# A change to a kernel

A Trainium2 kernel in raw Bass. Each change is traced through the code before it is run; then its result is given, and at the end why.

## The inputs

From the reference program:

~~~python
D_MODEL = 1024
BATCH = 1
SEQ = 256
DEPTH = 2
NSA_HEADS = 8
NSA_KV_GROUPS = 2
NSA_HPG = NSA_HEADS // NSA_KV_GROUPS
NSA_HEAD_DIM = 64
NSA_WIDTH = NSA_HEADS * NSA_HEAD_DIM
NSA_KV_WIDTH = NSA_KV_GROUPS * NSA_HEAD_DIM
NSA_N_KV = 6
CMP_BLOCK = 32
CMP_STRIDE = 16
SEL_BLOCK = 64
SEL_TOP_N = 16
WINDOW = 512
NSA_QBLOCK = 64
POOL_WINDOWS = (2, 4, 8, 16)
POOL_GROUPS = len(POOL_WINDOWS)
POOL_WIDTH = D_MODEL - NSA_WIDTH
POOL_GROUP_DIM = POOL_WIDTH // POOL_GROUPS
A_IN = NSA_WIDTH + NSA_N_KV * NSA_KV_WIDTH + 3 * NSA_HEADS + POOL_WIDTH
GLA_HEADS = 4
GLA_KEY_WIDTH = D_MODEL // 2
GLA_VAL_WIDTH = D_MODEL
GLA_DK = GLA_KEY_WIDTH // GLA_HEADS
GLA_DV = GLA_VAL_WIDTH // GLA_HEADS
GLA_GATE_RANK = 16
GLA_TAU = 16.0
GLA_CHUNK = 64
C_IN = 2 * GLA_KEY_WIDTH + 2 * GLA_VAL_WIDTH + GLA_GATE_RANK
D_FF = 4 * D_MODEL
N_EVEN = (DEPTH + 1) // 2
N_ODD = DEPTH // 2
ALPHA = (2 * DEPTH) ** 0.25
BETA = (8 * DEPTH) ** -0.25
LN_EPS = 1e-5
MASK_VALUE = -1e30
DEPTH_2 = 1
def setup_inputs(seed=0):
    out = dict(first_inputs(seed))
    for name, value in second_inputs(seed + 1).items():
        if name != "x":
            out[name + "_2"] = value
    return out
def setup_inputs(seed=0):
    import zlib
    import numpy as np
    out = dict(_drawn_inputs(seed))
    spreads = {}
    factors = {'a_cmp_pos': 8.0,
     'a_cmp_b1': 21.903,
     'c_gate_b': 5.487,
     'dn_norm_g_2': 2.846,
     'sgu_ln_g_2': 6.026,
     'sgu_ln_b_2': 37.303,
     'spatial_b_2': 2.9,
     'router_group_b_2': 6.204,
     'router_expert_b_2': 32.968,
     'ln2_b_2': 2.858}
    for name, (base, spread) in spreads.items():
        noise = np.random.default_rng([zlib.crc32(name.encode()), seed]).standard_normal(out[name].shape)
        drawn = base * np.exp(spread * noise) if base else spread * noise
        out[name] = __import__('jax').numpy.asarray(drawn.astype(out[name].dtype))
    for name, factor in factors.items():
        out[name] = (out[name] * factor).astype(out[name].dtype)
    return out
~~~

## The kernel

This version passes the check below. Parts that the changes do not touch are left out, as marked.

~~~python
from contextlib import ExitStack
import concourse.bass as bass
from concourse import mybir
ALU = mybir.AluOpType
ACT = mybir.ActivationFunctionType
AX = mybir.AxisListType
F32 = mybir.dt.float32
BF16 = mybir.dt.bfloat16
F32R = mybir.dt.float32r
P = 128
T = 256
TT = T // P
D = 1024
KT = D // P
BANK = 512
PIECE = 2048
# ... lines 17 to 28 left out
GROUPS = 4
PER_GROUP = NEXP // GROUPS
SLOT_TILES = GROUPS + 1
# ... lines 32 to 35 left out
def build(nc, A, out):
    def bc(ap, shape):
        return ap.broadcast_to(shape)
    with ExitStack() as ctx:
        def sb(name, shape, dt=F32):
            return ctx.enter_context(nc.sbuf_tensor(name, shape, dt))
        sems = {}
        def S(name):
            if name not in sems:
                sems[name] = ctx.enter_context(nc.semaphore(name))
            return sems[name]
        PS = ctx.enter_context(nc.psum_tensor("PS", [P, 8, BANK], F32))
# ... lines 48 to 72 left out
        NARROW_PARTS = (slice(0, 320), slice(320, 448))
# ... lines 74 to 80 left out
        slot_no = sb("slot_no", [P, SLOT_TILES * P])
# ... lines 82 to 87 left out
        first = sb("first", [P, 1], mybir.dt.int32)
# ... lines 89 to 136 left out
        a_S = carve(5664, 3, BANK)
        a_T = carve(7200, 3, BANK)
# ... lines 139 to 148 left out
        a_ps = carve(14240, 2, BANK)
        n_v = carve(13400, KT, T)
        f_h = carve(0, 4, BANK)
# ... lines 152 to 178 left out
        s_rn = carve(DB + 6156, 4 * BANK)
# ... lines 180 to 189 left out
        e_P = expert[:, 8192:9472].rearrange("p (t n) -> p t n", t=TT)
# ... lines 191 to 193 left out
        e_PT = expert[:, 12288:13568].rearrange("p (s n) -> p s n", s=SLOT_TILES)
        e_cl = expert[:, 13568:13584].rearrange("p (t a e) -> p t a e", t=TT, a=2)
# ... lines 196 to 199 left out
        e_c = carve(14816, SLOT_TILES, PER_GROUP)
        e_of = carve(14836, 4, GROUPS)
        r_hi, r_lo = (t[:].rearrange("p k n -> p (k n)").rearrange("p (t n) -> p t n", t=TT) for t in (o_hi, o_lo))
        e_hi, e_lo = (t[:, 0:TT] for t in (o_hi, o_lo))
# ... lines 204 to 206 left out
        def cols(pre, src, c0, n, first=0):
            for i in range(n):
                c = c0 + W * i
                chunks.append(((pre, first + i), [((0, P), src[:, c:c + W].rearrange("(k p) n -> p k n", p=P), (KT, W))]))
        def paired(pre, src, c0, n, first=0):
            for i in range(n):
                c, r = c0 + 2 * W * (i // 2), D // 2 * (i % 2)
                chunks.append(((pre, first + i), [((0, P), src[r:r + D // 2, c:c + 2 * W].rearrange("(k p) n -> p k n", p=P), (KT // 2, 2 * W))]))
        def rowsof(pre, src, r0, n, first=0):
            for i in range(n):
                r = r0 + W * i
                chunks.append(((pre, first + i), [((0, P), src[r:r + W, :].rearrange("(k p) n -> p k n", p=P), (2, D))]))
# ... lines 219 to 263 left out
        for e in range(NEXP):
            for h in range(2):
                ks = [(KT // 2 * h, KT // 2)] if (e, h) != (0, 0) else [(0, 2), (2, 2)]
                chunks.append((("gu", 2 * e + h), [(what, (e, k0), (kn, W)) for k0, kn in ks for what in ("gate", "up")]))
# ... lines 268 to 278 left out
        def parity(e, s):
            return s if s < TT else e % 2
# ... lines 281 to 284 left out
        def out_bank(t, half):
            return ((6, 7), (0, 2))[t][half]
# ... lines 287 to 289 left out
        first_expert = [name[0] for name, _ in chunks].index("gu")
# ... lines 291 to 294 left out
        before = []
# ... lines 296 to 301 left out
        for n, (name, parts) in enumerate(chunks):
            count[slots[n]] += 32 if name == ("gu", 0) else 16 * len(parts)
# ... lines 304 to 312 left out
        use, used = {}, [0] * 8
# ... lines 314 to 317 left out
        def claim(pe, name, bank):
            n = used[bank]
            used[bank] += 1
            use[name] = bank, n
            if n:
                pe.wait_ge(S(f"evac{bank}"), n)
            return PS[:, bank, :]
        def close(ins, name, chunk=None):
            bank, n = use[name]
            ins.then_inc(S(f"full{bank}"), 1)
            pieces_for[name] = reached[0]
            filled_by[name] = len(filled)
            if chunk is not None:
                release[chunk] = f"full{bank}", n + 1
        def full(eng, name):
            bank, n = use[name]
            eng.wait_ge(S(f"full{bank}"), n + 1)
            return PS[:, bank, :]
        def evacuated(ins, name):
            ins.then_inc(S(f"evac{use[name][0]}"), 1)
        def read_out(eng, name):
            bank, n = use[name]
# ... lines 340 to 346 left out
        def _(pe):
# ... lines 348 to 367 left out
            def high_products(out, w, x, token, first):
                for i in range(2):
                    a, b = (x[i], w) if token else (w, x[i])
                    mm(out, a, b, start=first and i == 0, stop=False, skip_group_check=True)
            def low_product(out, w, x, token, last):
                a, b = (x[0], w) if token else (w, x[0])
                return mm(out, a, b, start=False, stop=last, skip_group_check=True)
            def products(out, a_hi, a_lo, b_hi, b_lo, first, last):
                mm(out, a_hi, b_hi, start=first, stop=False, skip_group_check=True)
                mm(out, a_hi, b_lo, start=False, stop=False, skip_group_check=True)
                return mm(out, a_lo, b_hi, start=False, stop=last, skip_group_check=True)
            def by_feature(chunk, a_hi=x_hi, a_lo=x_lo, lo=0, hi=8, ready=None):
                n = take_high(chunk)
                wh, wl = colview(w_hi, n), colview(w_lo, n)
                ps = claim(pe, chunk, nxt(lo, hi))
                for m in range(2):
                    for k in range(KT):
                        if m == 0 and k % 2 == 0 and ready is not None:
                            read_out(pe, ready[k // 2])
                        c, o = slice(m * P, (m + 1) * P), slice(m * T, (m + 1) * T)
                        high_products(ps[:, o], wh[:, k, c], (a_hi[:, k, :], a_lo[:, k, :]), False, (m, k) == (0, 0))
                take_low(chunk)
                for m in range(2):
                    for k in range(KT):
                        c, o = slice(m * P, (m + 1) * P), slice(m * T, (m + 1) * T)
                        ins = low_product(ps[:, o], wl[:, k, c], (a_hi[:, k, :],), False, k == KT - 1)
                close(ins, chunk, chunk)
            def by_feature_twice(chunk, banks):
                n = take_high(chunk)
                wh, wl = colview(w_hi, n), colview(w_lo, n)
                turn[0] += 1
                names = [(chunk, m) for m in range(2)]
                for m in range(2):
                    ps = claim(pe, names[m], banks[m])
                    for k in range(KT):
                        mm(ps, wh[:, k, m * P:(m + 1) * P], x_both[:, :, k, :], start=k == 0, stop=False, skip_group_check=True)
                take_low(chunk)
                for m in range(2):
                    for k in range(KT):
                        ins = low_product(PS[:, banks[m], 0:T], wl[:, k, m * P:(m + 1) * P], (x_hi[:, k, :],), False, k == KT - 1)
                    close(ins, names[m], chunk if m else None)
            def very_first(chunk, lo, ready):
                n, reached[0] = part[chunk] % PARTS, part[chunk] + 1
                wh, wl = colview(w_hi, n), colview(w_lo, n)
                ps = claim(pe, chunk, nxt(lo, 8))
                for half in range(2):
                    ks = range(KT // 2 * half, KT // 2 * (half + 1))
                    pe.wait_ge(S("hi_split" if half else "first_hi"), 1)
                    for x_ in (x_hi, x_lo):
                        for m in range(2):
                            for k in ks:
# ... lines 419 to 423 left out
                                c, o = slice(m * P, (m + 1) * P), slice(m * T, (m + 1) * T)
                                mm(ps[:, o], wh[:, k, c], x_[:, k, :], start=x_ is x_hi and (m, k) == (0, 0), stop=False, skip_group_check=True)
                    pe.wait_ge(S("pieces_split" if half else "first_lo"), 1)
                    for m in range(2):
                        for k in ks:
                            c, o = slice(m * P, (m + 1) * P), slice(m * T, (m + 1) * T)
                            ins = low_product(ps[:, o], wl[:, k, c], (x_hi[:, k, :],), False, k == KT - 1)
                close(ins, chunk, chunk)
            def triples(chunk, bank, token=False):
                n = take_high(chunk)
                wh, wl = colview(w_hi, n), colview(w_lo, n)
                ps = claim(pe, chunk, bank)
                issued = 0
                for low in range(2):
                    if low:
                        take_low(chunk)
                    w_ = wl if low else wh
                    for m in range(2):
                        for k in range(KT):
                            c, o = slice(m * P, (m + 1) * P), slice(m * T, (m + 1) * T)
                            for i, x_ in enumerate((x_hi,) if low else (x_hi, x_lo)):
                                a, b = (x_[:, k, c], w_[:, k, :]) if token else (w_[:, k, c], x_[:, k, :])
                                ins = mm(ps[:, o], a, b, start=(low, m, k, i) == (0, 0, 0, 0), stop=bool(low) and k == KT - 1, skip_group_check=True)
# ... lines 447 to 452 left out
            def with_norm(chunk, bank, l):
                n = take(chunk)
                wh, wl = colview(w_hi, n), colview(w_lo, n)
                ps = claim(pe, chunk, bank)
                def high(m, b):
# ... lines 458 to 462 left out
                    for k in range(4 * b, 4 * b + 4):
                        if direct and k == 4 * b + 2:
                            pe.wait_ge(S("x_hi_vector"), 3 * l + 2 * m + b + (m == 0))
                        for i, w in enumerate((wh, wl)):
                            mm(ps[:, m * T:(m + 1) * T], x_hi[:, k, m * P:(m + 1) * P], w[:, k, :],
                               start=(m, k, i) == (0, 0, 0), stop=False, skip_group_check=True)
                def low(m, b):
                    pe.wait_ge(S("x_split"), 4 * (l + 1) + 2 * m + b + 1)
                    for k in range(4 * b, 4 * b + 4):
                        ins = mm(ps[:, m * T:(m + 1) * T], x_lo[:, k, m * P:(m + 1) * P], wh[:, k, :],
                                 start=False, stop=k == KT - 1, skip_group_check=True)
# ... lines 474 to 484 left out
            def pair_with_norm(pre, i, l):
# ... lines 486 to 488 left out
                def part(t, b, x_, w, first=False, last=False):
                    for k in range(KT // 2):
                        if x_ is x_hi and k == 2 and (t, b) != (0, 1):
                            pe.wait_ge(S("x_hi_vector"), 3 * l + 2 * t + b + (t == 0))
                        ins = mm(ps[t], x_[:, KT // 2 * b + k, t * P:(t + 1) * P], w[:, k, :], start=first and k == 0,
                                 stop=last and k == KT // 2 - 1, skip_group_check=True)
# ... lines 495 to 503 left out
                wh, wl = (w[:, n, :].rearrange("p (k n) -> p k n", k=KT // 2) for w in (w_hi, w_lo))
                rounded(0, 0)
                part(0, 0, x_hi, wh, first=True)
                part(0, 0, x_hi, wl)
                low(0, 0, wh)
# ... lines 509 to 515 left out
                part(1, 0, x_hi, wh, first=True)
                part(1, 0, x_hi, wl)
                spent(low(1, 0, wh), names[0])
# ... lines 519 to 522 left out
                for t in range(TT):
                    close(part(t, 1, x_hi, wl_, last=True), names[t], names[1] if t else None)
                    filled.append(names[t])
            def pair(pre, i, banks):
                names, ps, issued = ((pre, i), (pre, i + 1)), [None, None], 0
                for half in range(2):
                    n = take_high(names[half])
                    wh, wl = (w[:, n, :].rearrange("p (k n) -> p k n", k=KT // 2) for w in (w_hi, w_lo))
                    for j in range(2):
                        if half == 0:
                            ps[j] = claim(pe, names[j], banks[j])
                        for low in range(2):
                            if low and j == 0:
                                take_low(names[half])
                            for m in range(2):
                                c, o = slice((2 * j + m) * P, (2 * j + m + 1) * P), slice(m * T, (m + 1) * T)
                                for k in range(KT // 2):
                                    last = k == KT // 2 - 1
                                    for h, x_ in enumerate((x_hi,) if low else (x_hi, x_lo)):
                                        ins = mm(ps[j][:, o], (wl if low else wh)[:, k, c], x_[:, KT // 2 * half + k, :],
                                                 start=(half, low, m, k, h) == (0, 0, 0, 0, 0), stop=(half, low) == (1, 1) and last, skip_group_check=True)
                                        issued += 1
                                        if (low, m) == (1, 1) and last:
# ... lines 546 to 552 left out
            def token_pair(pre, i, banks, a_hi=x_hi, a_lo=x_lo, ready=None):
                names, ps, issued = ((pre, i), (pre, i + 1)), [None, None], 0
                for half in range(2):
                    n = take_high(names[half])
                    wh, wl = (w[:, n, :].rearrange("p (k n) -> p k n", k=KT // 2) for w in (w_hi, w_lo))
                    for j in range(2):
                        if half == 0:
                            ps[j] = claim(pe, names[j], banks[j])
                        c = slice(j * P, (j + 1) * P)
                        for low in range(2):
                            if low and j == 0:
                                take_low(names[half])
                            for k in range(KT // 2):
                                if (low, j) == (0, 0) and k % 2 == 0 and ready is not None:
                                    read_out(pe, ready[(KT // 2 * half + k) // 2])
                                last = low == 1 and k == KT // 2 - 1
                                for h, a_ in enumerate((a_hi,) if low else (a_hi, a_lo)):
                                    ins = mm(ps[j], a_[:, KT // 2 * half + k, c], (wl if low else wh)[:, k, :],
                                             start=(half, low, k, h) == (0, 0, 0, 0), stop=half == 1 and last, skip_group_check=True)
                                    issued += 1
                                    if last:
# ... lines 574 to 587 left out
            def by_token(chunk, lo=0, hi=8):
                n = take_high(chunk)
                wh, wl = colview(w_hi, n), colview(w_lo, n)
                ps = claim(pe, chunk, nxt(lo, hi))
                for t in range(TT):
                    for k in range(KT):
                        c = slice(t * P, (t + 1) * P)
                        high_products(ps[:, t * W:(t + 1) * W], wh[:, k, :], (x_hi[:, k, c], x_lo[:, k, c]), True, (t, k) == (0, 0))
                take_low(chunk)
                for t in range(TT):
                    for k in range(KT):
                        c = slice(t * P, (t + 1) * P)
                        ins = low_product(ps[:, t * W:(t + 1) * W], wl[:, k, :], (x_hi[:, k, c],), True, k == KT - 1)
                close(ins, chunk, chunk)
            def row_products(n, k0, t, half, first, last):
                wh, wl = rowview(w_hi, n), rowview(w_lo, n)
                for k in range(2):
                    c, b = slice(t * P, (t + 1) * P), slice(half * BANK, (half + 1) * BANK)
                    ins = products(PS[:, 2 * t + half, :], o_hi[:, k0 + k, c], o_lo[:, k0 + k, c], wh[:, k, b], wl[:, k, b],
                                   first and k == 0, last and k == 1)
                return ins
            def by_rows(chunk, k0, pre, first):
                n = take_high(chunk)
                wh, wl = rowview(w_hi, n), rowview(w_lo, n)
                for low in range(2):
                    if low:
                        take_low(chunk)
                    for t in range(TT):
                        for half in range(2):
                            if first and not low:
                                claim(pe, (pre, t, half), 2 * t + half)
                            for k in range(2):
                                c, b, out = slice(t * P, (t + 1) * P), slice(half * BANK, (half + 1) * BANK), PS[:, 2 * t + half, :]
                                if low:
                                    ins = low_product(out, wl[:, k, b], (o_hi[:, k0 + k, c],), True, False)
                                else:
                                    high_products(out, wh[:, k, b], (o_hi[:, k0 + k, c], o_lo[:, k0 + k, c]), True, first and k == 0)
# ... lines 625 to 655 left out
            def with_x(ps, name):
                pe.wait_ge(S("narrow_split"), 1 if name == "wga" else 2)
                o, n = NARROW[name]
                for k in range(KT):
                    c = slice(o + k * n, o + k * n + ps.shape[0])
                    ins = products(ps, n_hi[:, c], n_lo[:, c], x_hi[:, k, :], x_lo[:, k, :], k == 0, k == KT - 1)
# ... lines 662 to 724 left out
                            spent(ins, ("sout", i))
                    close(ins, ("m4", 1, half), ("sout", 3) if half else None)
            def gathered(out, r, k, slots, first):
                for t in range(TT):
                    ins = mm(out, r[:, t, k * P:(k + 1) * P], e_P[:, t, slots], start=first and t == 0, stop=t == TT - 1, skip_group_check=True)
                return ins
            def gate_up(e, half):
                if (e, half) == (0, 0):
                    n = part[("gu", 0)] % PARTS
                    pe.wait_ge(S("first_high"), 1)
                else:
                    n = take_high(("gu", 2 * e + half))
                wh, wl = (w[:, n, :].rearrange("p (u k n) -> p k u n", u=2, k=KT // 2) for w in (w_hi, w_lo))
                tiles = tiles_of(e)
                todo = [(low, s) for low in range(2) for s in tiles] if e == 0 else [(low, s) for s in tiles for low in range(2)]
                for low, s in todo:
                    if low:
                        ps = PS[:, use[("gu", e, s)][0], :]
                        if s == tiles[0]:
                            take_low(("gu", 2 * e + half))
                    else:
                        ps = PS[:, use[("gu", e, s)][0], :] if half else claim(pe, ("gu", e, s), parity(e, s))
                    ps = ps.rearrange("p (u n) -> p u n", u=2)
                    xh, xl = slot_x(x_hi, xs_hi, s), slot_x(x_lo, xs_lo, s)
                    for k in range(KT // 2):
                        x = tuple(t[:, KT // 2 * half + k, :] for t in (xh, xl))
                        if (e, s, low) == (0, 0, 0) and k % 2 == 0:
                            for what in ("x0h", "x0l"):
                                read_out(pe, (what, KT // 4 * half + k // 2))
                            if (half, k) == (0, 2):
                                take_high(("gu", 0))
                        if low:
                            ins = low_product(ps, wl[:, k], x, True, half == 1 and k == KT // 2 - 1)
                        else:
                            high_products(ps, wh[:, k], x, True, (half, k) == (0, 0))
                    if low and half:
                        close(ins, ("gu", e, s), ("gu", 2 * e + 1) if s == tiles[-1] else None)
                    elif low and s == tiles[-1]:
                        spent(ins, ("gu", 2 * e))
                    yield
            def rest_gathered(k):
                for i, (what, r) in enumerate((("xsh", r_hi), ("xsl", r_lo))):
                    ps = claim(pe, (what, k), 4 + 2 * (k % 2) + i)
                    close(gathered(ps[:, 0:3 * P], r, k, slice(T, SLOT_TILES * P), True), (what, k))
            def placement_turned(j):
                ps = claim(pe, ("PT", j), 2 + (j + 1) % 2)
                for i in range(2 * j, min(2 * j + 2, SLOT_TILES)):
                    for t in range(TT):
                        o = (i - 2 * j) * T + t * P
                        ins = nc.tensor.transpose(ps[:, o:o + P], e_P[:, t, i * P:(i + 1) * P].bitcast(F32), ident[:])
                close(ins, ("PT", j))
            def hidden_spread(e, s):
                read_out(pe, ("gu", e, s))
                ps = claim(pe, ("hT", e, s), 2 + parity(e, s))
# ... lines 779 to 792 stand in the diff
                    ps = claim(pe, ("hT", e, s), 2 + parity(e, s))
                    for k in range(2):
                        ins = nc.tensor.transpose(ps[:, k * P:(k + 1) * P], e_h[:, parity(e, s), k * P:(k + 1) * P], ident[:])
                    close(ins, ("hT", e, s))
            def expert_down(e):
                n = take_high(("ed", e))
                wh, wl = rowview(w_hi, n), rowview(w_lo, n)
                i, j = e // PER_GROUP, e % PER_GROUP
                for s in tiles_of(e):
                    read_out(pe, ("hT", e, s))
                    c = slice(parity(e, s) * P, parity(e, s) * P + P)
                    def part_of(low, half):
                        b, out = slice(half * BANK, (half + 1) * BANK), PS[:, y_bank(s, half), :]
                        for k in range(2):
                            h_hi, h_lo = e_hi[:, k, c], e_lo[:, k, c]
                            if low:
                                ins = low_product(out, wl[:, k, b], (h_hi,), True, e in last_of and k == 1)
                            else:
                                high_products(out, wh[:, k, b], (h_hi, h_lo), True, j == 0 and k == 0)
                        if low and e in last_of:
                            close(ins, ("y", s, half), ("ed", e) if half and s else None)
                        elif (low, half) == (1, 1) and s:
# ... lines 815 to 824 left out
            def spread(t, tiles, first=False, last=False, halves=(0, 1)):
                for half in halves:
                    if first:
                        claim(pe, ("m5", t, half), out_bank(t, half))
                    out = PS[:, out_bank(t, half), :]
                    for s in tiles:
                        read_out(pe, ("y", s, half))
                        for i, y in enumerate(e_y[s]):
                            ins = mm(out, e_PT[:, s, t * P:(t + 1) * P], y[:, half * BANK:(half + 1) * BANK],
                                     start=first and (s, i) == (tiles[0], 0), stop=last and (s, i) == (tiles[-1], 1), skip_group_check=True)
                    if last:
                        close(ins, ("m5", t, half), ("ed", NEXP - 1) if (t, half) == (1, 1) else None)
# ... lines 837 to 841 left out
            for t in range(TT):
                pe.wait_ge(S(f"x_in{t}"), 16)
                for j in range(4):
                    for k in (2 * j, 2 * j + 1):
                        o = (k - 2 * j) * T + t * P
                        ins = nc.tensor.transpose(PS[:, j, o:o + P], xt[:, t, k * P:(k + 1) * P], ident[:])
# ... lines 848 to 868 left out
            cmp_used.extend(use["ac1"])
# ... lines 870 to 875 left out
            for g in range(2):
                mm(ps[g * 64:g * 64 + 64, 0:15], w2c[:, 0, :], a_g1[:, g * 15:g * 15 + 15], start=True, stop=True, skip_group_check=True)
            for g in range(2):
                ins = mm(ps[:, P + g * 64:P + g * 64 + 64], a_g1v[:, g].rearrange("p i c -> p (i c)"), w2c[:, 1, :], start=True, stop=True, skip_group_check=True)
# ... lines 880 to 898 left out
            def scores(u):
# ... lines 900 to 903 left out
                mm(ps.rearrange("p (h k) -> p h k", h=nh)[:, :, t * P:nk], identb[:], maskb[:].unsqueeze(1).broadcast_to([P, nh, P]),
                   start=True, stop=False, skip_group_check=True)
                for i in range(nh):
                    head = (h * nh + i)
                    ins = mm(ps[:, i * nk:(i + 1) * nk], a_q[:, head, t * P:(t + 1) * P], a_kk[:, g, a, 0:nk],
                             start=False, stop=True, skip_group_check=True)
# ... lines 910 to 920 left out
            def values(u, n):
# ... lines 922 to 924 left out
                for kb in range(1 + t):
                    o = h * nh * P
                    ins = mm(PS[:, t, o:o + nh * P], a_v2[kb][:, a, 64 * g:64 * g + P],
                             a_T[:, n % 3, kb * nh * P:(kb + 1) * nh * P], start=False, stop=(kb == t), skip_group_check=True)
# ... lines 929 to 941 left out
            for t in range(TT):
                claim(pe, ("o", t), t)
                for g in range(2):
                    for i in range(4):
                        mm(PS[:, t, i * P:(i + 1) * P], a_vc2[:, i, 64 * g:64 * g + P], a_pcT[:, g, t, :],
                           start=(g + i == 0), stop=False, skip_group_check=True)
# ... lines 948 to 1025 left out
            for j in range(2):
                ps = claim(pe, ("gu", j), nxt())
                for h in (2 * j, 2 * j + 1):
                    ins = mm(ps[:, (h - 2 * j) * T:(h - 2 * j + 1) * T], c_k2[:, h, :], c_v[:, 0, h * T:(h + 1) * T], start=True, stop=True)
                close(ins, ("gu", j))
# ... lines 1031 to 1033 left out
            for j in range(2):
                read_out(pe, ("gu", j))
            for h in range(4):
                ps = claim(pe, ("go", h), nxt())
                for e in range(2):
                    for t in range(TT):
                        ins = mm(ps[:, e * T + t * P:e * T + (t + 1) * P], c_v[:, t, h * T + e * P:h * T + (e + 1) * P], c_at[:, t, h, :],
                                 start=(t == 0), stop=(t == 0), skip_group_check=True)
                    ins = mm(ps[:, e * T + P:(e + 1) * T], c_S[:, h, e * P:(e + 1) * P], c_q3[:, h, :], start=False, stop=True, skip_group_check=True)
# ... lines 1043 to 1269 left out
            def kept_busy(n):
                for _ in range(n):
                    mm(PS[:, 5, :].rearrange("p (a b) -> p a b", a=4), identb[:], maskb[:].unsqueeze(1).broadcast_to([P, 4, P]), start=True, stop=True)
# ... lines 1273 to 1281 left out
            mm(ps[:, 0:12].rearrange("p (a g) -> p a g", a=3)[:, 0:2], onesb[:], start_of[:].unsqueeze(1).broadcast_to([P, TT, GROUPS]),
               start=True, stop=False, skip_group_check=True)
            pe.wait_ge(S("routed"), 1)
            mm(ps[:, 0:4], trib[:], in_group[:, 0], start=False, stop=True, skip_group_check=True)
            for o in (4, 8):
                mm(ps[:, o:o + 4], onesb[:], in_group[:, 0], start=False, stop=False, skip_group_check=True)
            pe.wait_ge(S("routed"), 2)
            for o, last in ((4, trib), (8, onesb)):
                ins = mm(ps[:, o:o + 4], last[:], in_group[:, 1], start=False, stop=True, skip_group_check=True)
            close(ins, "rank")
            kept_busy(9)
            pe.wait_ge(S("placed"), 1)
            pe.wait_ge(S("r_hi"), TT)
            for what, r, banks in (("x0h", r_hi, (6, 7, 2, 3)), ("x0l", r_lo, (4, 5, 6, 7))):
                if r is r_lo:
                    pe.wait_ge(S("r_split"), TT)
                for j in range(4):
                    ps = claim(pe, (what, j), banks[j])
                    for k in (2 * j, 2 * j + 1):
                        ins = gathered(ps[:, (k - 2 * j) * T:(k - 2 * j + 1) * T], r, k, slice(0, T), k == 2 * j)
# ... lines 1302 to 1317 stand in the diff
            placement_turned(0)
            placement_turned(1)
            expert_down(0)
            placement_turned(2)
            for e in range(2, NEXP):
                if e == PER_GROUP:
                    for what in ("xsh", "xsl"):
                        read_out(pe, (what, KT - 1))
                advance(gate_up(e, 0))
                hidden_turned(e - 1)
                advance(gate_up(e, 1))
                expert_down(e - 1)
                if e == NEXP - 3:
# ... lines 1331 to 1341 stand in the diff
            steps = [0]
            def after(ins):
                steps[0] += 1
                ins.then_inc(S("vec_step"), 1)
                ve.wait_ge(S("vec_step"), steps[0])
            pieces = [0]
            def split_ahead(n, ahead=PARTS - 1):
                while pieces[0] < min(n + ahead, len(split)):
                    m = pieces[0]
                    pieces[0] += 1
                    ve.wait_ge(S("hi_split"), m + 1)
                    v.tensor_tensor(w_lo[:, m % PARTS], ring_at(index[split[m]]), w_hi[:, m % PARTS].bitcast(F32), ALU.subtract)\
                        .then_inc(S("pieces_split"), 1)
            def bank(name, ahead=PARTS - 1):
                split_ahead(pieces_for[name], ahead)
                return full(ve, name)
            def read(name, ahead=PARTS - 1):
                split_ahead(pieces_for[name], ahead)
                read_out(ve, name)
# ... lines 1361 to 1366 left out
            def moments(l, t, alpha, halves=(0, 1), ahead=1):
                if l:
                    ve.wait_ge(S("xt_ready"), TT * (l - 1) + t + 1)
                for n in halves:
                    ps = bank((f"m{l}", t, n), ahead)
                    r, x = res[:, t, n * BANK:(n + 1) * BANK], xt[:, t, n * BANK:(n + 1) * BANK]
                    evacuated(v.scalar_tensor_tensor(r, x, alpha, ps, ALU.mult, ALU.add), (f"m{l}", t, n))
                    read((f"m{l}", t, n), ahead)
                    ins = v.bn_stats(st[:, 16 * t + 6 * n:16 * t + 6 * n + 6], r)
                after(ins)
                if n == 0:
                    return
                v.bn_aggr(st[:, 16 * t + 12:16 * t + 14], st[:, 16 * t:16 * t + 12]).then_inc(S("variance"), 1)
            def normalize(t):
                ve.wait_ge(S("deviation"), n_norm[0] * TT + t + 1)
                after(v.reciprocal(st[:, 16 * t + 15:16 * t + 16], st[:, 16 * t + 14:16 * t + 15]))
                for n in range(2):
                    r = res[:, t, n * BANK:(n + 1) * BANK]
                    v.tensor_scalar(r, r, st[:, 16 * t + 12:16 * t + 13], st[:, 16 * t + 15:16 * t + 16], ALU.subtract, ALU.mult).then_inc(S("normed"), 1)
            def low_half(l, t, b):
# ... lines 1387 to 1391 left out
                ks, ts = slice(4 * b, 4 * b + 4), slice(t * P, (t + 1) * P)
                v.tensor_tensor(x_lo[:, ks, ts], n_v[:, ks, ts], x_hi[:, ks, ts].bitcast(F32), ALU.subtract).then_inc(S("x_split"), 1)
            def affine_half(l, t, b):
                ps = bank((f"nT{l}", t, b, 1), 0 if t else 1)
                ks, ts = slice(4 * b + 2, 4 * b + 4), slice(t * P, (t + 1) * P)
# ... lines 1397 to 1399 left out
                evacuated(ins, (f"nT{l}", t, b, 1))
                if (t, b) != (0, 1):
                    read_out(ve, (f"nT{l}", t, b, 1))
                    v.tensor_copy(x_hi[:, ks, ts], n_v[:, ks, ts]).then_inc(S("x_hi_vector"), 1)
            def last_norm(l, alpha):
                ve.wait_ge(S("affine"), 32 * 7)
                def half(ap, t, n):
                    return ap[:, t, n * BANK:(n + 1) * BANK]
                def centred(t):
                    ve.wait_ge(S("variance"), n_norm[0] * TT + t + 1)
                    for n in range(2):
                        r = half(res, t, n)
                        v.scalar_tensor_tensor(r, r, st[:, 16 * t + 12:16 * t + 13], half(gb, 0, n), ALU.subtract, ALU.mult).then_inc(S("centred"), 1)
                def scaled(t):
                    ve.wait_ge(S("deviation"), n_norm[0] * TT + t + 1)
                    after(v.reciprocal(st[:, 16 * t + 15:16 * t + 16], st[:, 16 * t + 14:16 * t + 15]))
                    for n in range(2):
                        ve.wait_ge(S("centred"), 2 * t + n + 1)
                        v.scalar_tensor_tensor(half(xt, t, n), half(res, t, n), st[:, 16 * t + 15:16 * t + 16], half(gb, 1, n), ALU.mult, ALU.add)\
# ... lines 1419 to 1427 stand in the diff
                moments(l, 0, alpha)
                normalize(0)
                moments(l, 1, alpha, (0,))
                affine_half(l, 0, 0)
                affine_half(l, 0, 1)
                moments(l, 1, alpha, (1,))
                low_half(l, 0, 0)
                normalize(1)
                n_norm[0] += 1
                low_half(l, 0, 1)
                affine_half(l, 1, 0)
                affine_half(l, 1, 1)
                low_half(l, 1, 0)
                low_half(l, 1, 1)
            n_norm = [0]
            v.memset(rows, 0.0).then_inc(S("rows_zero"), 1)
            v.memset(ones[:], 1.0)
            v.memset(cst[:, 0:1], LN_EPS)
            v.memset(cst[:, 1:2], NORM_EPS)
# ... lines 1447 to 1460 left out
            halves = [slice(h * PIECE // 2, (h + 1) * PIECE // 2) for h in range(2)]
            ve.wait_ge(S("first_weights"), 16)
            v.tensor_copy(w_hi[:, 0, halves[0]], ring[:, 0, halves[0]]).then_inc(S("first_hi"), 1)
            for h in range(2):
# ... lines 1465 to 1469 left out
                v.tensor_tensor(w_lo[:, 0, halves[h]], ring[:, 0, halves[h]], w_hi[:, 0, halves[h]].bitcast(F32), ALU.subtract)\
# ... lines 1471 to 1558 left out
            for t in range(TT):
                ve.wait_ge(S("attn_hi"), t + 1)
                ps = bank(("o", t)).rearrange("p (i q) -> p i q", i=4)
                c = slice(t * P, (t + 1) * P)
# ... lines 1563 to 1610 left out
            for t in range(TT):
                read(("gb", t))
                ts = slice(t * P, (t + 1) * P)
# ... lines 1614 to 1634 left out
            for j in range(2):
                ps = bank(("gu", j))
                evacuated(v.tensor_copy(flat(c_S[:, 2 * j:2 * j + 2]), ps), ("gu", j))
# ... lines 1638 to 1672 left out
            def gated(hb):
# ... lines 1674 to 1679 left out
                for j in range(2):
# ... lines 1681 to 1683 left out
                    v.tensor_tensor(o, o, s_rn[:, j * BANK:(j + 1) * BANK], ALU.mult).then_inc(S("dn_gated"), 1)
# ... lines 1685 to 1696 left out
            for hb in range(2):
                hs = slice(4 * hb, 4 * hb + 4)
# ... lines 1699 to 1705 left out
                def convolve(n):
# ... lines 1707 to 1711 left out
                    first = (n // 2) * 8 + 4 * hb + 2 * (n % 2)
                    for tap in range(3, -1, -1):
                        for m in range(2):
                            o, x = s_acc[:, n % 2, m], s_raw[:, n % 2, m, tap:tap + T]
                            wt = cw[:, tap * 24 + first + m:tap * 24 + first + m + 1]
# ... lines 1717 to 1729 left out
                for n in range(4):
                    ve.wait_ge(S("qk_rnorm"), 4 * hb + n + 1)
                    x = flat((s_q if n < 2 else s_k)[:, 2 * (n % 2):2 * (n % 2) + 2])
                    v.scalar_tensor_tensor(x, x, float(P) ** -0.5 if n < 2 else 1.0, s_rn[:, n * BANK:(n + 1) * BANK],
# ... lines 1734 to 1786 left out
            for t in range(TT):
                ve.wait_ge(S("v_gelu"), 4)
                for i in range(2):
                    ins = v.bn_stats(st[:, 16 * t + 6 * i:16 * t + 6 * i + 6], u_v[:, t, i * BANK:(i + 1) * BANK])
# ... lines 1791 to 1823 left out
            for i in range(4):
# ... lines 1825 to 1830 left out
                if i % 2:
                    for j in (i - 1, i):
                        ps = bank(("yT", j)).rearrange("p (k t) -> p k t", k=4)
                        ve.wait_ge(S("y_hi"), j + 1)
                        ks, ts = slice(4 * (j // 2), 4 * (j // 2) + 4), slice(j % 2 * P, (j % 2 + 1) * P)
# ... lines 1836 to 1842 left out
            def centred(t):
                ve.wait_ge(S("variance"), n_norm[0] * TT + t + 1)
                for n in range(2):
                    b = slice(n * BANK, (n + 1) * BANK)
                    v.scalar_tensor_tensor(xt[:, t, b], res[:, t, b], st[:, 16 * t + 12:16 * t + 13], gb[:, 0, b], ALU.subtract, ALU.mult)\
                        .then_inc(S("r_centred"), 1)
            def scaled(t):
                ve.wait_ge(S("deviation"), n_norm[0] * TT + t + 1)
                after(v.reciprocal(st[:, 16 * t + 15:16 * t + 16], st[:, 16 * t + 14:16 * t + 15]))
                for n in range(2):
                    ve.wait_ge(S("r_centred"), 2 * t + n + 1)
                    x = xt[:, t, n * BANK:(n + 1) * BANK]
                    ins = v.scalar_tensor_tensor(x, x, st[:, 16 * t + 15:16 * t + 16], gb[:, 1, n * BANK:(n + 1) * BANK], ALU.mult, ALU.add)
# ... lines 1856 to 1869 left out
            moments(4, 0, ALPHA2, ahead=0)
            centred(0)
            scaled(0)
            moments(4, 1, ALPHA2, (0,), 0)
            group_of(0)
            moments(4, 1, ALPHA2, (1,), 0)
# ... lines 1876 to 1899 left out
            v.tensor_reduce(first[:], largest, AX.X, ALU.max).then_inc(S("first_known"), 1)
# ... lines 1901 to 1906 left out
            def placed(slots):
                for t in range(TT):
                    ins = v.tensor_scalar(e_P[:, t, slots], slot_no[:, slots], sm(4)[:, t, 0:1], None, ALU.is_equal)
                ins.then_inc(S("placed"), 1)
            placed(slice(0, T))
            low_rows(0)
            low_rows(1)
            placed(slice(T, SLOT_TILES * P))
            for j in range(4):
                evacuated(v.tensor_copy(flat(x_lo[:, 2 * j:2 * j + 2]), full(ve, ("x0l", j))), ("x0l", j))
            split_ahead(part[("gu", 0)] + 1, 0)
# ... lines 1918 to 1923 left out
            split_ahead(part[("gu", 1)] + 1, 0)
# ... lines 1925 to 1931 left out
            after(v.tensor_copy(e_cl[:, :, 0], sm(8)))
            v.tensor_tensor(e_cl[:, :, 1], sm(8), e_cl[:, :, 0].bitcast(F32), ALU.subtract).then_inc(S("combined"), 1)
            split_ahead(part[("gu", 2)] + 1, 0)
            ps = full(ve, "ct")[:, 0:8 * SLOT_TILES].rearrange("p (s a e) -> p s a e", s=SLOT_TILES, a=2)
            after(v.tensor_copy(e_c, ps[:, :, 0]))
            evacuated(v.tensor_tensor(e_c, e_c, ps[:, :, 1], ALU.add), "ct")
            read_out(ve, "ct")
            def hidden(e):
                for s in tiles_of(e):
                    ps = bank(("gu", e, s))
                    ve.wait_ge(S("expert_silu"), h_count(e, s))
                    evacuated(v.scalar_tensor_tensor(e_h[:, parity(e, s)], ps[:, W:], e_c[:, s, e % PER_GROUP:e % PER_GROUP + 1],
                                                     e_sg[:, parity(e, s)], ALU.mult, ALU.mult), ("gu", e, s))
            def hidden_low(e):
                for s in tiles_of(e):
                    ps = bank(("hT", e, s))[:, 0:T].rearrange("p (k n) -> p k n", k=2)
                    ve.wait_ge(S("expert_hi"), h_count(e, s))
                    c = slice(parity(e, s) * P, parity(e, s) * P + P)
                    evacuated(v.tensor_tensor(e_lo[:, :, c], ps, e_hi[:, :, c].bitcast(F32), ALU.subtract), ("hT", e, s))
            def rows_low(e):
                for s in tiles_of(e):
                    for half in range(2):
                        b = slice(half * BANK, (half + 1) * BANK)
# ... lines 1955 to 1960 left out
            def spread_low(e):
                ps = bank(("hT", e, SLOT_TILES - 1)).rearrange("p (k n) -> p k n", k=2)
                ve.wait_ge(S("expert_hi"), h_count(e, SLOT_TILES - 1))
                evacuated(v.tensor_tensor(e_lo, ps, e_hi.bitcast(F32), ALU.subtract), ("hT", e, SLOT_TILES - 1))
# ... lines 1965 to 1978 left out
        def _(act):
# ... lines 1980 to 2020 left out
            def layer_norm(l, last=False):
# ... lines 2022 to 2024 left out
                if not last:
# ... lines 2026 to 2033 left out
                if not last:
# ... lines 2035 to 2043 left out
            half = slice(PIECE // 2, PIECE)
# ... lines 2045 to 2108 left out
            for j in range(2):
                ps = bank(("ap", j))
                for g in (2 * j, 2 * j + 1):
                    o = slice((g - 2 * j) * T, (g - 2 * j + 1) * T)
# ... lines 2113 to 2129 left out
            for t in range(TT):
                copy(("gv", t), c_v[:, t, 0:BANK])
# ... lines 2132 to 2147 left out
            for t in range(TT):
                copy(("gv", 2 + t), c_v[:, t, BANK:])
# ... lines 2150 to 2174 left out
            def keep_filled(name):
                while kept[0] < filled_by[name]:
# ... lines 2177 to 2179 left out
                    if what == "uv" and i >= 6:
                        copy(chunk, u_v[:, i % 2, BANK:])
# ... lines 2182 to 2198 left out
            def rnorm(what, hb, N, scale, out):
                def r(m):
                    return s_rn[:, m * BANK:(m + 1) * BANK]
# ... lines 2202 to 2217 left out
            for t in range(TT):
                copy(("uv", 4 + t), u_v[:, t, 0:BANK])
# ... lines 2220 to 2303 left out
            for i in range(4):
                read(("uv", 4 + i))
                g = u_v[:, i % 2, i // 2 * BANK:(i // 2 + 1) * BANK]
                a(g, g, ACT.Gelu).then_inc(S("v_gelu"), 1)
            def u_half(i):
                copy(("uv", i), u_u[:, i % 2, i // 2 * BANK:(i // 2 + 1) * BANK], func=ACT.Gelu)
# ... lines 2310 to 2363 left out
            m = part[("gu", 0)]
            sem, value = landed[("gu", 0)]
            w_first, r_first = (w.rearrange("p (u k n) -> p u k n", u=2, n=W) for w in (w_hi[:, m % PARTS], ring_at(index[("gu", 0)])))
# ... lines 2367 to 2372 left out
            split_ahead(part[("gu", 1)] + 1, 0)
# ... lines 2374 to 2376 left out
            split_ahead(part[("gu", 2)] + 1, 0)
            def gate(e):
                for s in tiles_of(e):
                    ps = bank(("gu", e, s))
                    a(e_sg[:, parity(e, s)], ps[:, 0:W], ACT.Silu).then_inc(S("expert_silu"), 1)
            def hidden_high(e):
                for s in tiles_of(e):
                    ps = bank(("hT", e, s))[:, 0:T].rearrange("p (k n) -> p k n", k=2)
                    c = slice(parity(e, s) * P, parity(e, s) * P + P)
                    a(e_hi[:, :, c], ps, ACT.Copy).then_inc(S("expert_hi"), 1)
            def rows_high(e):
                for s in tiles_of(e):
                    for half in range(2):
                        ps = bank(("y", s, half))
                        a(e_y[s][0][:, half * BANK:(half + 1) * BANK], ps, ACT.Copy).then_inc(S("expert_rows"), 1)
# ... lines 2392 to 2394 left out
            def placement_out(j):
                ps = bank(("PT", j))
                n = min(2, SLOT_TILES - 2 * j)
                evacuated(a(flat(e_PT[:, 2 * j:2 * j + n]), ps[:, 0:n * T], ACT.Copy), ("PT", j))
# ... lines 2399 to 2410 left out
            ps = bank(("hT", NEXP - 1, SLOT_TILES - 1)).rearrange("p (k n) -> p k n", k=2)
            a(e_hi, ps, ACT.Copy).then_inc(S("expert_hi"), 1)
            rows_high(NEXP - 2)
            layer_norm(5, last=True)
        @block.gpsimd
        def _(pool):
# ... lines 2417 to 2450 left out
            gp.iota(slot_no[:].bitcast(mybir.dt.int32), pattern=[[1, SLOT_TILES * P]], base=1, channel_multiplier=0)
# ... lines 2452 to 2526 left out
            read_out(pool, ("gu", 1, 1))
            load_affine(6)
        @block.sync
        def _(sp):
# ... lines 2531 to 2580 left out
            for n, (name, parts) in enumerate(chunks):
# ... lines 2582 to 2595 left out
                if name[0] in ("gu", "ed"):
                    if first_group is None:
                        sp.wait_ge(S("first_known"), 1)
                        first_group = sp.value_load(first[0:1, 0:1], min_val=0, max_val=GROUPS - 1)
# ... lines 2600 to 2611 left out
            for i in range(2 * TT):
                t, c = i // 2, slice(i % 2 * BANK, (i % 2 + 1) * BANK)
# ... lines 2614 to 2635 left out
~~~

## The check

Each version is built for the chip and then run in the instruction-level simulator with its race detector on. The run must end, and the outputs must be finite and agree with the reference within bounds. A version can fail by a data race, a semaphore race, a deadlock, NaN or inf, wrong values, a read of memory that it has not written, or a refusal by the build. The simulator fills memory that was never written with NaN and refuses most reads of bytes that still belong to an earlier tile.

## Change 1, to the kernel above

~~~diff
--- before.py
+++ after.py
@@ -779,14 +779,13 @@
                 for k in range(2):
                     ins = mm(ps[:, k * T:(k + 1) * T], e_h[:, parity(e, s), k * P:(k + 1) * P], e_PT[:, s].bitcast(F32), start=True, stop=True)
                 close(ins, ("hT", e, s))
-            def last_down(t):
+            def last_down(t, half):
                 n = take(("ed", NEXP - 1))
                 wh, wl = rowview(w_hi, n), rowview(w_lo, n)
                 read_out(pe, ("hT", NEXP - 1, SLOT_TILES - 1))
-                for half in range(2):
-                    for k in range(2):
-                        b, c = slice(half * BANK, (half + 1) * BANK), slice(t * P, (t + 1) * P)
-                        products(PS[:, out_bank(t, half), :], e_hi[:, k, c], e_lo[:, k, c], wh[:, k, b], wl[:, k, b], False, False)
+                for k in range(2):
+                    b, c = slice(half * BANK, (half + 1) * BANK), slice(t * P, (t + 1) * P)
+                    products(PS[:, out_bank(t, half), :], e_hi[:, k, c], e_lo[:, k, c], wh[:, k, b], wl[:, k, b], False, False)
             def hidden_turned(e):
                 for s in tiles_of(e):
                     read_out(pe, ("gu", e, s))
@@ -1302,16 +1301,19 @@
                     close(ins, (what, j))
             for half in range(2):
                 advance(gate_up(0, half))
-            pe.wait_ge(S("combined"), 1)
-            ps = claim(pe, "ct", 2)
-            for s in range(SLOT_TILES):
-                for t in range(TT):
-                    ins = mm(ps[:, 8 * s:8 * s + 8], e_P[:, t, s * P:(s + 1) * P],
-                             e_cl[:, t].rearrange("p a e -> p (a e)"), start=(s, t) == (0, 0), stop=t == TT - 1, skip_group_check=True)
-            close(ins, "ct")
+            def combination_by_slot():
+                pe.wait_ge(S("combined"), 1)
+                ps = claim(pe, "ct", 2)
+                for s in range(SLOT_TILES):
+                    for t in range(TT):
+                        ins = mm(ps[:, 8 * s:8 * s + 8], e_P[:, t, s * P:(s + 1) * P],
+                                 e_cl[:, t].rearrange("p a e -> p (a e)"), start=(s, t) == (0, 0), stop=t == TT - 1, skip_group_check=True)
+                close(ins, "ct")
             pe.wait_ge(S("placed"), 2)
             for half in range(2):
                 for i, _ in enumerate(gate_up(1, half)):
+                    if (half, i) == (0, 1):
+                        combination_by_slot()
                     rest_gathered(KT // 2 * half + i)
                 if half == 0:
                     hidden_turned(0)
@@ -1331,11 +1333,12 @@
                     spread(0, range(SLOT_TILES - 1), first=True)
             hidden_spread(NEXP - 1, SLOT_TILES - 1)
             spread(1, range(SLOT_TILES - 1), first=True, halves=(0,))
-            last_down(0)
-            spread(0, (SLOT_TILES - 1,), last=True)
-            spread(1, range(SLOT_TILES - 1), first=True, halves=(1,))
-            last_down(1)
-            spread(1, (SLOT_TILES - 1,), last=True)
+            for t in range(TT):
+                for half in range(2):
+                    last_down(t, half)
+                    spread(t, (SLOT_TILES - 1,), last=True, halves=(half,))
+                if t == 0:
+                    spread(1, range(SLOT_TILES - 1), first=True, halves=(1,))
         @block.vector
         def _(ve):
             v = nc.vector
@@ -1419,9 +1422,8 @@
                             .then_inc(S("xt_ready"), 1)
                 moments(l, 0, alpha)
                 centred(0)
-                moments(l, 1, alpha, (0,))
                 scaled(0)
-                moments(l, 1, alpha, (1,))
+                moments(l, 1, alpha)
                 centred(1)
                 scaled(1)
             def layer_norm(l, alpha):
~~~

### Trace

1. The diff, hunk by hunk.
 - `last_down(t, half)`: the inner loop over `half` goes, and one call issues products into `out_bank(t, half)` only. It reads `e_hi`, `e_lo` and the ("ed", NEXP-1) weights.
 - The "ct" block becomes `combination_by_slot()`: wait on `combined`, claim of bank 2, ten matmuls from `e_P` and `e_cl`, close on `full2`. It is called inside the loop over `gate_up(1, 0)` at `(half, i) == (0, 1)`.
 - The tail: per `(t, half)` a `last_down`, then `spread` of tile 4 with `last=True`. The first spread for t=1, half 1 now follows both closes of t=0. Banks are 6, 7, 0, 2.
 - `last_norm`: `scaled(0)` comes before both halves of `moments(l, 1, alpha)`. Buffers are `st`, `res`, `xt`, `gb`; semaphores are `m5` full/evac, `centred`, `deviation`, `variance`.

2. `last_down`. Over four calls, banks 6, 7, 0, 2 each receive 2 x 3 matmuls with `first=False`. Each needs its group already started. Banks 6 and 7 are started by `spread(0, range(SLOT_TILES - 1), first=True)`, bank 0 by `halves=(0,)`, and bank 2 by `halves=(1,)` after t=0. The last stands before `last_down(1, 1)` in the new loop, since `t == 0` is handled before t=1 begins. `take` is now called four times for one chunk instead of twice; its body is left out. The accumulation order within each bank is first spread, down, last spread, as before.

3. Tail closes. `spread(t, (4,), last=True, halves=(half,))` closes `("m5", t, half)` and, only for `(1, 1)`, passes `("ed", NEXP - 1)`. That release stays on the final matmul group, after all four `last_down` calls. Does the claim of bank 2 for ("m5",1,1) move past another claim of bank 2? Between its old and new places stand only calls that claim nothing (`first` is False), so its use number is unchanged.

4. `last_norm`. `scaled(0)` waits for `deviation` of t=0, which needs `variance` of t=0, incremented by `bn_aggr` in `moments(l, 0, alpha)`, already issued. Nothing in `scaled(0)` needs `res` for t=1. The `st` columns 0..15 and 16..31 are disjoint between the two tokens. `centred` values 1 and 2 come from `centred(0)`, before `scaled(0)` waits for them. This closes on the printed waits, as far as the ScalarE side, partly left out, gives `deviation` for t=0 without needing t=1.

5. Where does "ct" now stand in PE order? `gate_up` is a generator. `enumerate(gate_up(1, half))` runs its body up to the first `yield` before the loop body runs with i=0. For e=1, `todo = [(low, s) for s in tiles for low in range(2)]`. The loop uses `rest_gathered(KT // 2 * half + i)` with KT = 8; for k to cover 0..7 with four yields per half, `tiles_of(1)` has two tiles. `tiles_of` itself is left out, but `SLOT_TILES = GROUPS + 1`, `e_hi` addressing by `parity`, and `(e, s, low) == (0, 0, 0)` in the e=0 case agree with tiles 0 and 1. New PE order for half 0:
 - step (low 0, s 0): `take_high(("gu", 2))`, `claim(pe, ("gu", 1, 0), parity(1, 0))`, high products, yield;
 - `rest_gathered(0)`;
 - step (low 1, s 0): `take_low(("gu", 2))`, low products, yield;
 - `combination_by_slot()`, then `rest_gathered(1)`.

6. Weight pieces first: does `take_low(("gu", 2))` need something behind VectorE's "ct" wait? VectorE issues `split_ahead(part[("gu", 2)] + 1, 0)` before `full(ve, "ct")`, so that piece is split in time. ScalarE also has `split_ahead(part[("gu", 2)] + 1, 0)` before `gate`. This closes.

7. Now the bank claims that moved ahead of "ct". `rest_gathered(0)` claims banks 4 and 5, last held by ("x0l", 0) and ("x0l", 1). VectorE copies those out in `for j in range(4): evacuated(v.tensor_copy(...), ("x0l", j))`, ahead of `combined`. This closes.

8. The claim in step (low 0, s 0): `parity(e, s)` returns `s if s < TT`, so ("gu", 1, 0) goes to bank 0. In `gate_up(0, 0)` the same expression put ("gu", 0, 0) in bank 0. `claim` does `if n: pe.wait_ge(S(f"evac{bank}"), n)`, where n counts all earlier uses of bank 0, ("gu", 0, 0) being the newest. Each use gets one `evacuated` increment, so PE needs the increment for ("gu", 0, 0) before it can start expert 1.

9. Who gives that increment? The ScalarE reader `gate(e)` ends with `.then_inc(S("expert_silu"), 1)` and does not call `evacuated`. The printed call for this name is in VectorE's `hidden(e)`:
 `evacuated(v.scalar_tensor_tensor(e_h[:, parity(e, s)], ps[:, W:], e_c[:, s, ...], e_sg[...]), ("gu", e, s))`.
 `hidden` is defined, and so can be called, only after these VectorE lines:
 `ps = full(ve, "ct")...`, `after(v.tensor_copy(e_c, ps[:, :, 0]))`, `evacuated(..., "ct")`, `read_out(ve, "ct")`.
 It also reads `e_c`, which those lines produce. `full` is `eng.wait_ge(S("full2"), n + 1)` on the VectorE queue.

10. Could that wait be met early? With bank 2 used by ("x0h", 2) and then "ct", n + 1 counts the close of "ct", one `then_inc` per use. The next claimant of bank 2, ("hT", 0, 0), comes from `hidden_turned(0)` after half 0, further down the same PE queue. No other increment of `full2` can fill the count. VectorE takes instructions in order, which the Trainium skill states as strict FIFO for that engine, so `hidden(0)` cannot pass the wait.

11. The cycle, with the engines run by hand:
 - PE finishes `gate_up(0, 0)` and `gate_up(0, 1)`, closing ("gu", 0, 0) and ("gu", 0, 1).
 - PE passes `placed >= 2`, then stops at `evac0 >= n`, where n includes ("gu", 0, 0).
 - ScalarE runs `gate(0)` and raises `expert_silu`.
 - VectorE raises `combined`, splits piece ("gu", 2), then stops at `full2` for "ct".
 - "ct" is closed by PE two yields past its own stop.
 In the earlier order the "ct" matmuls stood before `gate_up(1, 0)`, so VectorE could go on to `hidden(0)`. Moving the block below the claim removes that.

12. Does the cycle depend on tile numbering? It needs the first tile of expert 1 to share a bank with one of expert 0. With s < TT the bank is s for both experts, and two tiles per expert in group 0 are what the four yields require. If a tile s >= TT were present, its bank would still be 0 or 1 by `e % 2`, both last filled by expert 0, and hence evacuated only by `hidden(0)`.

13. Weighing. The tail and `last_norm` show no fault in the printed lines. The move of "ct" makes PE wait on `evac0` for VectorE's `hidden(0)`, while VectorE waits on `full2` for a close that PE issues later. No timing avoids this, and nothing before it on the path misreads data. The forecast is a deadlock at the claim of ("gu", 1, 0).

Verdict before the run: it deadlocks (chance of passing: 3 in 100).

### Result

The version deadlocked.

~~~text
DeadlockException: Deadlock detected!
simulate(): machine quiescent with 45 timeline(s) still parked — deadlock:
  core 0 I-10993: parked on SemWait { wait: SyncWait { sync_type: semaphore, id: 119, ant_name: Some("full4"), wait_mode: sem_ge_imm, wait_value: Some(68), wait_reg: None }, receive_overhead_ns: 8 }
  core 0 I-11518: parked on SemWait { wait: SyncWait { sync_type: semaphore, id: 110, ant_name: Some("evac1"), wait_mode: sem_ge_imm, wait_value: Some(37), wait_reg: None }, receive_overhead_ns: 8 }
  core 0 I-11892: parked on SemWait { wait: SyncWait { sync_type: semaphore, id: 115, ant_name: Some("pieces_split"), wait_mode: sem_ge_imm, wait_value: Some(139), wait_reg: None }, receive_overhead_ns: 0 }
  core 0 I-6423: parked on SemWait { wait: SyncWait { sync_type: semaphore, id: 109, ant_name: Some("evac0"), wait_mode: sem_ge_imm, wait_value: Some(41), wait_reg: None }, receive_overhead_ns: 29 }
[cut]
~~~

## Trying a fix

Steps 8 to 11 found this fault. The wait for `evac0` at 41 is likely PE's claim of ("gu", 1, 0), and `full4` at 68 likely ("xsh", 0), which `rest_gathered(0)` closes later. The message is cut before any `full2` line. "ct" must close before that claim.

~~~diff
--- before.py
+++ after.py
@@ -1311,8 +1311,7 @@
                 close(ins, "ct")
             pe.wait_ge(S("placed"), 2)
+            combination_by_slot()
             for half in range(2):
                 for i, _ in enumerate(gate_up(1, half)):
-                    if (half, i) == (0, 1):
-                        combination_by_slot()
                     rest_gathered(KT // 2 * half + i)
                 if half == 0:
~~~

"ct" now closes before the claim of ("gu", 1, 0), so VectorE can pass `full2`, run `hidden(0)` and raise `evac0`. `combined` needs only VectorE work that precedes its wait for "ct", and bank 2 keeps its order of users. The remaining risk lies in what the deadlock hid: four calls of `take` for one chunk, and `scaled(0)` raising `xt_ready` before token 1's first wait. Both look ordered in the printed lines, so a pass is likely. Chance of passing: 80 in 100.

The patched version passed the check.

The run confirms the cure in the simulator; the patched version was not run on a chip. The moved call, its overlap with expert 1, is given up. "`combined` needs only VectorE work" is false: VectorE first waits at `full(ve, ("x0l", j))` for PE. "Both look ordered in the printed lines" goes too far: the body of `take` and the other increments of `xt_ready` are left out, so that part rested on lines not shown. "`"ct"` must close before that claim" holds while expert 1 shares expert 0's banks; other banks for expert 1 are another place to mend. The tail and `last_norm` were not tested alone.

## Why change 1 failed

The rule comes from `claim`: a claim on PE's queue waits for every earlier use of its bank to be evacuated, so what that evacuation needs from PE must be issued before the claim. Closing "ct" before `gate_up(1, 0)` protected these lines before the change.

A chip would hang too (not run): the Trainium skill, "Debugging Trainium Hangs", names an unsatisfiable set of semaphore waits.

The trace in hindsight. The forecast was right; steps 8 to 11 decided it. Two side steps describe a move that the diff does not make. Step 1 says the first spread for t=1, half 1 "now follows both closes of t=0"; it did before too, after `last_down(0)` and `spread(0, (SLOT_TILES - 1,), last=True)`. Step 3 speaks of "its old and new places", but its place relative to them did not change. Step 1's semaphore list for `last_norm` also leaves out `xt_ready`, which `scaled` raises and `moments` waits on when `l` is not 0. These counts hold: ten "ct" matmuls, banks 6, 7, 0, 2, and "ct" two yields past the stop.

Step 5's two tiles rest on an inference, since `tiles_of` is left out; step 2's `take` and step 4's ScalarE side are left out as well. The calls of `gate` and `hidden` are also not printed. The patched version keeps the tail and `last_norm` and passed, which settles the doubts of steps 2 and 4 for the simulator.

To carry over. When a block of matmuls is moved later past a PSUM bank claim on the same queue, check whether the engine that must evacuate that bank first waits for the moved block's result.
